# A change to a kernel

A Trainium2 kernel in raw Bass. Each change is traced through the code before it is run; then its result is given, and at the end why.

## The inputs

From the reference program:

~~~python
D_MODEL = 1024
BATCH = 1
SEQ = 128
DEPTH = 2
DEC_BATCH = 1
DEC_SEQ = 128
PAST_LEN = 128
GRID_W = 64
N_EVEN = (DEPTH + 1) // 2
N_ODD = DEPTH // 2
A_W = D_MODEL // 2
DH_A = 64
H_A = A_W // DH_A
NA_KH = 8
NA_KW = 16
QCB = 16
KCB = 32
NCB = GRID_W // QCB
B_W = D_MODEL // 2
DK = 128
DV = 128
H_B = B_W // DK
CONV_K = 3
CHUNK = 64
MIX_W = A_W + B_W
IN_COLS = 3 * A_W + 4 * B_W + 4 * H_B
POOL_WINDOWS = (2, 4, 8, 16)
POOL_G = D_MODEL // len(POOL_WINDOWS)
D_FF = 7 * D_MODEL // 2
N_EXP = 8
TOP_K = 2
EPS = 1e-6
NEG_INF = -1e30
kernel_name = 'hybrid_diffusion_prefix_step'
_drawn_inputs = setup_inputs
def setup_inputs(seed: int = 0) -> dict:
    key = jax.random.key(seed)
    keys = iter(jax.random.split(key, 40))
    def nrm(shape, scale):
        return jax.random.normal(next(keys), shape, jnp.float32) * scale
    d = D_MODEL
    dt = jnp.exp(jax.random.uniform(next(keys), (N_EVEN, 2, H_B), jnp.float32, math.log(1e-3), math.log(1e-1)))
    a_log = jnp.log(jax.random.uniform(next(keys), (N_EVEN, 2, H_B), jnp.float32, 1.0, 16.0))
    return {
        'x_prompt': nrm((BATCH, SEQ, d), 1.0),
        'x_sample': nrm((DEC_BATCH, DEC_SEQ, d), 1.0),
        'cache_k_ctx': nrm((DEC_BATCH, N_EVEN, PAST_LEN, H_A, DH_A), 1.0),
        'cache_v_ctx': nrm((DEC_BATCH, N_EVEN, PAST_LEN, H_A, DH_A), 1.0),
        'state_delta': nrm((DEC_BATCH, N_EVEN, 2, H_B, DK, DV), 0.1),
        'c': nrm((DEC_BATCH, d), 1.0),
        'c_ctx': nrm((d,), 1.0),
        'w_mod': nrm((DEPTH, d, 6 * d), 0.5 * d ** -0.5),
        'b_mod': nrm((DEPTH, 6 * d), 0.02),
        'norm_g': 1.0 + nrm((DEPTH, 2, d), 0.1),
        'final_g': 1.0 + nrm((d,), 0.1),
        'w_in': nrm((N_EVEN, d, IN_COLS), d ** -0.5),
        'conv_w': nrm((N_EVEN, CONV_K, 3 * B_W), CONV_K ** -0.5),
        'a_log': a_log,
        'dt_bias': dt + jnp.log(-jnp.expm1(-dt)),
        'rpb': nrm((N_EVEN, H_A, 2 * NA_KH - 1, 2 * NA_KW - 1), 0.1),
        'o_gain': 1.0 + nrm((N_EVEN, DV), 0.1),
        'w_out': nrm((N_EVEN, MIX_W, d), MIX_W ** -0.5),
        'ffn_gate': nrm((N_EVEN, d, D_FF), d ** -0.5),
        'ffn_up': nrm((N_EVEN, d, D_FF), d ** -0.5),
        'ffn_down': nrm((N_EVEN, D_FF, d), D_FF ** -0.5),
        'pool_w': nrm((N_ODD, len(POOL_WINDOWS), POOL_G, POOL_G), POOL_G ** -0.5),
        'pool_scale': 1.0 + nrm((N_ODD, d), 0.1),
        'w_router': nrm((N_ODD, d, N_EXP), d ** -0.5),
        'moe_gate': nrm((N_ODD, N_EXP, d, D_FF), d ** -0.5),
        'moe_up': nrm((N_ODD, N_EXP, d, D_FF), d ** -0.5),
        'moe_down': nrm((N_ODD, N_EXP, D_FF, d), D_FF ** -0.5),
    }
def setup_inputs(seed=0):
    import zlib
    import numpy as np
    out = dict(_drawn_inputs(seed))
    spreads = {}
    factors = {'rpb': 32.299, 'o_gain': 3.639, 'cache_k_ctx': 3.035}
    for name, (base, spread) in spreads.items():
        noise = np.random.default_rng([zlib.crc32(name.encode()), seed]).standard_normal(out[name].shape)
        drawn = base * np.exp(spread * noise) if base else spread * noise
        out[name] = __import__('jax').numpy.asarray(drawn.astype(out[name].dtype))
    for name, factor in factors.items():
        out[name] = (out[name] * factor).astype(out[name].dtype)
    return out
~~~

## The kernel

This version passes the check below. Parts that the changes do not touch are left out, as marked.

~~~python
from contextlib import ExitStack
import concourse.bass as bass
from concourse import mybir
F32 = mybir.dt.float32
R32 = mybir.dt.float32r
I32 = mybir.dt.int32
U32 = mybir.dt.uint32
BF16 = mybir.dt.bfloat16
ALU = mybir.AluOpType
ACT = mybir.ActivationFunctionType
AX = mybir.AxisListType
P = 128
D = 1024
KT = D // P
NB = 2
H_A, DH_A, A_W = 8, 64, 512
H_B, DK, B_W = 4, 128, 512
GRID_W = 64
NA_KW = 16
NROW = P // GRID_W
CONV_K = 3
# ... lines 22 to 28 left out
RAW = 6
# ... lines 30 to 33 left out
MOD_KT = 8
MOD_GROUPS = 6
WOUT = 14
FFN = 18
UNITS_E = 6 * NC
MOE = FFN + UNITS_E
# ... lines 40 to 44 left out
REGION = 3 * P
# ... lines 46 to 83 left out
assert PASS_UNITS % RING == 0 and PASS_PARTS % 4 == 0 and len(UNITS) == PASS_UNITS
def mods(g):
# ... lines 86 to 92 stand in the diff
MOE_N = len(ORDER)
assert MOE_N % RAW == 0 and UNITS_E % RAW == 0 and FFN % SPLIT == 0 and MOE % SPLIT == 0
WIN_ORDER = (("b", 3), ("b", 4), ("b", 5), ("aq", 0), ("ak", 1), ("av", 2), ("z", 6))
# ... lines 96 to 110 left out
def flat2(t):
    return t.rearrange("p a b -> p (a b)")
def rep(ap, axis, n):
    shape = list(ap.shape)
    shape.insert(axis, n)
    return ap.unsqueeze(axis).broadcast_to(shape)
def build(nc, x_prompt, x_sample, cache_k, cache_v, state0, c, c_ctx, w_mod, b_mod, norm_g, final_g,
# ... lines 118 to 121 left out
    with top:
# ... lines 123 to 125 left out
        rows_io = nc.dram_tensor("rows_io", (N_EXP * REGION, D), F32, kind="Internal").ap()
        gate_rows = nc.dram_tensor("gate_rows", (4, NB, D), F32, kind="Internal").ap()
        raw_full = [top.enter_context(nc.semaphore(f"raw_full{i}")) for i in range(RAW)]
        ps = top.enter_context(nc.psum_tensor("ps", [P, 8, 512], F32))
# ... lines 130 to 136 left out
        ab = sbuf(top, "ab", [NB, 16])
        alog = sbuf(top, "alog", [8])
        dtb = sbuf(top, "dtb", [8])
# ... lines 140 to 146 left out
        ident = sbuf(top, "ident", [P])
        ones = sbuf(top, "ones", [P])
        eps = sbuf(top, "eps", [1])
# ... lines 150 to 161 left out
        conv_cols = cols[:, 48:84].rearrange("p (i t) -> p i t", i=CONV_K)
        pscale_cols = cols[:, 84:92]
        mixer = ExitStack()
        tri = sbuf(mixer, "tri", [4, P])
        lev = sbuf(mixer, "lev", [LEVELS, 2, P], BF16)
        b_ch = sbuf(mixer, "b_ch", [12, 256])
        R = sbuf(mixer, "R", [16, P])
        qTA = R[:, 0:8].rearrange("p (a c) n -> p a (c n)", c=2)
        kTA = R[:, 8:16].rearrange("p (a c) n -> p a (c n)", c=2)
        vA = sbuf(mixer, "vA", [NB, 512])
        z = sbuf(mixer, "z", [NB, 512])
        y = sbuf(mixer, "y", [NB, D])
        bias = sbuf(mixer, "bias", [H_A, P])
        rev = sbuf(mixer, "rev", [P])
        kc = sbuf(mixer, "kc", [512])
        vc = sbuf(mixer, "vc", [512])
        kcT = sbuf(mixer, "kcT", [4, P])
        s0 = sbuf(mixer, "s0", [2, H_B, DK])
        w_ab = y[:, 0, 0:P].rearrange("p (k n) -> p k n", n=16)
        sm = sbuf(mixer, "sm", [24, 16])
# ... lines 182 to 189 left out
        T = [sbuf(work, f"T{i}", [16, P]) for i in range(7)]
        work.close()
        decay, attn, LT, CTa, X, XT, M1 = T
# ... lines 193 to 209 left out
        sg = sbuf(dense, "sg", [NB, 512])
# ... lines 211 to 257 left out
        picked = (spare[:, 0:2], spare[:, 2:4])
        late_row, late_col = band, tmp[:, 0].rearrange("p (v n) -> p v n", n=P)
# ... lines 260 to 269 stand in the diff
        def load(sp, s0, slot, src):
            sp.wait_ge(s["lo_ready"], s0 - RAW + 1)
            sp.dma_start(raw[:, slot % RAW], src).then_inc(raw_full[slot % RAW], 16)
        def load_unit(sp, unit, src):
# ... lines 274 to 277 left out
            dst = raw[:, n % RAW]
            if len(src.shape) == 4:
                dst = dst.rearrange("p (v j) n -> p v j n", v=2)
            sp.dma_start(dst, src).then_inc(raw_full[n % RAW], 16)
# ... lines 282 to 289 left out
        def unit_hi(act, i):
            n = AT["split", i]
            split_hi(act, i, n, i, n // RAW + 1)
        def unit_lo(dve, i):
            split_lo(dve, i, AT["split", i], i)
# ... lines 295 to 324 left out
        def _(sp):
# ... lines 326 to 343 left out
            def bias_loads():
                nh, nr, nd = rpb.shape[1:]
                for qr in range(NROW):
                    for kr in range(NROW):
                        src = bass.AP(tensor=rpb.tensor, offset=(nr // 2 + kr - qr) * nd + nd // 2 - (GRID_W - 1),
                                      ap=[[1, GRID_W], [nr * nd, nh], [1, GRID_W]])
                        fetch(bias[qr * GRID_W:(qr + 1) * GRID_W, :, kr * GRID_W:(kr + 1) * GRID_W], src, "bias_loaded")
            def mod_load(i):
                g, kt = i // MOD_KT, i % MOD_KT
                row = w_mod[g // 3].rearrange("(t p) n -> t p n", p=P)[kt]
                if g < 5:
                    first = (0, 2048, 4096, 1024, 3072)[g]
                    load_unit(sp, ("mod", i), row[:, first:first + 2048].rearrange("p (j n) -> p j n", n=512))
                else:
                    load_unit(sp, ("mod", i), row.rearrange("p (v j n) -> p v j n", j=2, n=512)[:, 0:6:5])
# ... lines 359 to 365 left out
            for i, (_, ch) in enumerate(WIN_ORDER):
# ... lines 367 to 369 left out
                    bias_loads()
                for h in range(2):
# ... lines 372 to 382 stand in the diff
            def swiglu(s0, slot0, gate, up, down):
                for k in range(4):
                    load(sp, s0 + k, slot0 + k, rows(gate if k < 2 else up, 4 * (k % 2), 0))
                with sp.Fori(1, NC) as cc:
                    m = s0 + 6 * cc - 2
                    for k in range(6):
                        src = (rows(gate if k < 2 else up, 4 * (k % 2), cc * 512) if k < 4 else
# ... lines 390 to 399 left out
            def row_load(p, i, e):
# ... lines 401 to 404 left out
                src = rows_io.rearrange("(e r) n -> e r n", r=REGION)[e, p * n:p * n + n]
# ... lines 406 to 468 left out
        def _(pool):
            steps = [0]
            def step(ins):
                steps[0] += 1
                ins.then_inc(s["pool_step"], 1)
                pool.wait_ge(s["pool_step"], steps[0])
# ... lines 475 to 486 left out
            pool.sem_inc(s["consts_ready"], 1)
# ... lines 488 to 504 left out
            for r in range(NROW):
                v = bias[r * GRID_W:(r + 1) * GRID_W].rearrange("p h (r c) -> p (h r) c", r=NROW)
                hi = GRID_W - NA_KW
                keep(v[:, :, 0:hi], [[0, H_A * NROW], [1, hi]], NA_KW // 2 - GRID_W + 1, 1, fill=NEG)
# ... lines 509 to 522 stand in the diff
                if l >= 3:
                    pool.wait_ge(s["m1_turned"], 4 * (l - 2))
                for b in range(NB):
                    pool.wait_ge(s["LT_saved"], b + 1)
                    nc.gpsimd.tensor_tensor(CT[(l - 1) % 2][:, 8 * b:8 * b + 8].rearrange("p (d h) n -> p d h n", d=2),
                                            LTd[:, 8 * b:8 * b + 8].rearrange("p (d h) n -> p d h n", d=2),
                                            rep(lev[:, l, :, 0:HB], 2, H_B), ALU.mult).then_inc(s["ct_ready"], 1)
            def mask_attn(b):
                pool.wait_ge(s["L_beta"], NB + b + 1)
                v = attn[:, 8 * b:8 * b + 8].rearrange("p (d h) n -> p d h n", d=2)
                nc.gpsimd.tensor_tensor(v, v, rep(tri[:, 0:2], 2, H_B), ALU.mult).then_inc(s["attn_masked"], 1)
            pool.wait_ge(s["L_masked"], 2)
# ... lines 535 to 639 left out
        def _(act):
            steps = [0]
            def step(ins):
                steps[0] += 1
                ins.then_inc(s["act_step"], 1)
                act.wait_ge(s["act_step"], steps[0])
# ... lines 646 to 649 left out
            def copy_rows(g, bank):
                act.wait_ge(s["mod_used"], MOD_KT * (g + 1))
                nc.scalar.activation(mrows[g], ps[:, bank, :], ACT.Copy).then_inc(s["mod_rows_copied"], 1)
# ... lines 653 to 662 left out
            def preload(func, i):
                nc.scalar.activation(junk[:, i:i + 1], eps[:, :], func)
            def modulate(m, i, hTf, hTh=None):
                for b in range(NB):
                    act.wait_ge(s["xn_turned"], 2 * m + b + 1)
                    for t in range(4, KT):
                        last = nc.scalar.activation(hTf[:, t, b * P:b * P + P], ps[:, 4 + 2 * b + t // 4, (t % 4) * P:(t % 4 + 1) * P],
                                                    ACT.Identity, scale=scp[:, i, t, b:b + 1],
                                                    bias=mcol[:, i // 2, 24 * (i % 2) + t, b:b + 1])
# ... lines 672 to 682 left out
            def copy_proj(i):
                kind, _ = WIN_ORDER[i]
                act.wait_ge(s["weights_used"], used(2 * i + 1))
                b0 = 4 * (i % 2)
                if kind == "b":
                    out, scale = b_ch[:, 4 * i:4 * i + 4], 1.0
                else:
                    out, scale = {"aq": (qTA, DH_A ** -0.5), "ak": (kTA, 1.0), "av": (vA, 1.0), "z": (z, 1.0)}[kind]
                    out = out[:, :, :]
                src = ps[:, b0:b0 + 2, :]
# ... lines 693 to 751 stand in the diff
            act.wait_ge(s["ktok_turned"], 1)
            nc.scalar.activation(b_ch[:, 8:10], ps[:, 6].rearrange("p (a n) -> p a n", a=2), ACT.Copy).then_inc(s["ktok_saved"], 1)
# ... lines 754 to 771 left out
            def save_xt(l, g):
# ... lines 773 to 778 left out
                else:
                    last = nc.scalar.activation(flat2(XTd[:, 4 * g:4 * g + 4]), ps[:, 2 + g % 2, 0:256], ACT.Copy)
                last.then_inc(s["xt_saved"], 1)
            def save_attn(b):
# ... lines 783 to 788 stand in the diff
                save_m1(l, 0)
# ... lines 790 to 798 left out
                if l == 0:
                    act.wait_ge(s["ks_turned"], 1)
# ... lines 801 to 963 left out
        def _(dve):
            steps = [0]
            VT = nc.vector.tensor_tensor
            def step(ins):
                steps[0] += 1
                ins.then_inc(s["dve_step"], 1)
                dve.wait_ge(s["dve_step"], steps[0])
# ... lines 971 to 973 left out
            nc.vector.tensor_copy(flat(bcol), ps[:, 6, 128:224]).then_inc(s["cols_saved"], 1)
            step(nc.vector.memset(cstat[:, :, :], 0.0))
            nc.vector.tensor_copy(cstat[:, :, 0:2], csil.rearrange("p (b k) -> p k b", b=NB)).then_inc(s["cols_saved"], 1)
            mcol_all = mcol.rearrange("p l k b -> p (l k) b")
            def save_cols(g, bank):
                dve.wait_ge(s["mod_cols_turned"], g + 1)
                first = (0, 16, 32, 56, 72, None)[g]
                cuts = (((slice(48, 56), slice(0, 2)), (slice(88, 96), slice(2, 4))) if g == 5 else
                        ((slice(first, first + 16), slice(0, 4)),))
                for cut, j in cuts:
                    last = VT(mcol_all[:, cut, :].rearrange("p (j t) b -> p j t b", t=4),
                              ps[:, bank, :].rearrange("p (t j w) -> p j t w", j=4, w=32)[:, j, :, 0:NB],
                              rep(flat(bcol)[:, cut].rearrange("p (j t) -> p j t", t=4), 3, NB), ALU.add)
                last.then_inc(s["mod_cols_saved"], 1)
            def scales(i, saved):
                dve.wait_ge(s["mod_cols_saved"], saved)
                c = 24 * (i % 2) + 8
                step(nc.vector.scalar_tensor_tensor(scp[:, i], mcol[:, i // 2, c:c + 8], 1.0,
                                                    rep(ng_cols[:, i], 2, NB), ALU.add, ALU.mult))
# ... lines 993 to 1000 left out
            def modulate(m, i, hTf, hTh=None, hTl=None):
# ... lines 1002 to 1008 left out
                for b in range(NB if hTh is not None else 0):
                    dve.wait_ge(s["h_hi_ready"], 2 * m + b + 1)
                    VT(hTl[:, :, b * P:b * P + P], hTf[:, :, b * P:b * P + P], hTh[:, :, b * P:b * P + P].bitcast(F32),
                       ALU.subtract).then_inc(s["h_lo_ready"], 1)
            norm(0)
            save_cols(0, 0)
            scales(0, 1)
            dve.sem_inc(s["scp_ready"], 1)
# ... lines 1017 to 1054 stand in the diff
                    last = VT(decay[:, cut], ps[:, 6 + d].rearrange("p (h n) -> p h n", n=P),
                              rep(sm[:, 10, cut], 2, P), ALU.subtract)
# ... lines 1057 to 1062 stand in the diff
            dve.wait_ge(s["consts_ready"], 3)
            for i in range(3):
                dve.wait_ge(s["scores_turned"], i + 1)
                nc.vector.tensor_reduce(mx[:, i], ps[:, 2 * i:2 * i + 2, :].rearrange("p a (c n) -> p (a c) n", n=P),
                                        AX.X, ALU.max).then_inc(s["mx_ready"], 1)
            dve.wait_ge(s["mx_ready"], 3)
            step(VT(mx[:, 3], mx[:, 1], mx[:, 2], ALU.max))
# ... lines 1070 to 1098 stand in the diff
                    last = VT(y[:, b, 0:512].rearrange("p (a r n) -> p a r n", r=2, n=DH_A)[:, :, par],
# ... lines 1100 to 1114 stand in the diff
            for strip in strips:
                for d in range(2):
# ... lines 1117 to 1120 left out
            VT(Xd, rep(ident_d, 1, 16), Xd, ALU.subtract).then_inc(s["xx_saved"], 4)
            def update_level(l):
                dve.wait_ge(s["xx_saved"], 4 * l + 4)
                for g in range(4):
                    cut = slice(4 * g, 4 * g + 4)
                    dve.wait_ge(s["xx_turned"], 4 * l + g + 1)
                    out = ps[:, 4 + g % 2, 0:256].rearrange("p (i n) -> p i n", n=HB)
                    if l < LAST:
                        VT(Xd[:, cut], Xd[:, cut], out, ALU.subtract).then_inc(s["xx_saved"], 1)
# ... lines 1130 to 1140 stand in the diff
                    cut = slice(8 * b + 4 * d, 8 * b + 4 * d + 4)
                    last = VT(attn[:, cut], bank(6 + b), decay[:, cut], ALU.mult)
                last.then_inc(s["L_beta"], 1)
            update_level(3)
            dve.wait_ge(s["ktok_saved"], 4)
            dve.wait_ge(s["g_ready"], 2)
# ... lines 1147 to 1382 left out
        def _(pe):
            MM = nc.tensor.matmul
            def turn(out, src, n=P):
                return nc.tensor.transpose(out, src, ident[0:n, 0:n])
# ... lines 1387 to 1391 left out
            def mod_product(i, bank):
                g, kt = i // MOD_KT, i % MOD_KT
                n = AT["mod", i]
                pe.wait_ge(raw_full[n % RAW], 16 * (n // RAW + 1))
                for j in range(4):
                    last = MM(ps[32 * j:32 * j + 32, bank, :], cstat[:, kt, :], raw[:, n % RAW, j, :],
                              start=kt == 0, stop=kt == MOD_KT - 1)
                last.then_inc(s["mod_used"], 1)
            def turn_cols(g, bank):
                pe.wait_ge(s["mod_rows_copied"], g + 1)
                for t in range(4):
                    last = turn(ps[:, bank, t * P:t * P + P], mrows[g][:, t * P:t * P + P])
                last.then_inc(s["mod_cols_turned"], 1)
# ... lines 1405 to 1411 left out
            for i in range(MOD_KT):
                mod_product(i, 0)
                if i == 5:
                    pe.wait_ge(s["cols_saved"], 1)
                    turn_xn(0, 0, xn0)
            turn_cols(0, 0)
            pe.wait_ge(s["small_loaded"], 64)
            pe.wait_ge(s["cols_saved"], 1)
            for b in range(NB):
                pe.wait_ge(s["hT_by_scalar"], b + 1)
                pe.wait_ge(s["hT_by_vector"], b + 1)
# ... lines 1423 to 1428 stand in the diff
                b0 = 4 * (i % 2)
                if i >= 2:
                    pe.wait_ge(s["proj_saved"], i - 1)
                for h in range(2):
# ... lines 1433 to 1437 left out
                    for q in range(4):
                        out = ps[:, b0 + q // 2, (q % 2) * 256:(q % 2 + 1) * 256]
                        for t in range(4):
                            kt = 4 * h + t
                            wh = w_hi[:, n % SPLIT, t, q * P:q * P + P]
                            MM(out, wh, hTh0[:, kt, :], start=kt == 0 and q % 2 == 0, stop=False)
                            MM(out, wh, hTl0[:, kt, :], start=False, stop=False)
# ... lines 1445 to 1467 stand in the diff
                        MM(ps[:, bank0 + par, :], rev[:, :], bias.rearrange("p (a r) n -> p r a n", r=2)[:, par], start=True, stop=False)
                for a in range(4):
                    for par in range(2):
                        rowsl = slice(64 * par, 64 * par + 64)
# ... lines 1472 to 1517 stand in the diff
                    cut = slice(h * DH_A, h * DH_A + DH_A)
                    last = MM(ps[:, b, cut], PT[b][:, at], vA[:, b, cut], start=True, stop=b == 0)
# ... lines 1520 to 1541 stand in the diff
                    pe.wait_ge(s["ktok_saved"], 2)
# ... lines 1543 to 1553 stand in the diff
            def m1(l, g):
# ... lines 1555 to 1587 left out
            def turn_attn(b):
                pe.wait_ge(s["attn_masked"], 2 + b)
                pe.wait_ge(s["attnT_saved" if b else "mod_cols_saved"], 1 if b else 4)
                for i in range(8 * b, 8 * b + 8):
                    last = turn(ps[:, 6 + (i % 8) // 4, (i % 4) * P:(i % 4 + 1) * P], attn[:, i])
# ... lines 1593 to 1598 stand in the diff
                m1(l, 1)
# ... lines 1600 to 1611 left out
                    xt(l, 1)
# ... lines 1613 to 1618 stand in the diff
                        for h in range(H_B):
                            last = MM(ps[:, 6 + b, h * P:h * P + P], tile(0, h, b), tile(1, h, b), start=True, stop=True)
                    last.then_inc(s["qk_turned"], 1)
                if l in (3, 4):
                    pe.wait_ge(s["L_beta"], 4)
# ... lines 1624 to 1896 left out
~~~

## The check

Each version is built for the chip and then run in the instruction-level simulator with its race detector on. The run must end, and the outputs must be finite and agree with the reference within bounds. A version can fail by a data race, a semaphore race, a deadlock, NaN or inf, wrong values, a read of memory that it has not written, or a refusal by the build. The simulator fills memory that was never written with NaN and refuses most reads of bytes that still belong to an earlier tile.

## Change 1, to the kernel above

~~~diff
--- before.py
+++ after.py
@@ -86,7 +86,7 @@
     return [("mod", MOD_KT * g + kt) for kt in range(MOD_KT)]
 def splits(a, b):
     return [("split", i) for i in range(a, b)]
-ORDER = (mods(0) + splits(0, WOUT) + mods(1) + mods(2) + splits(WOUT, WOUT + 2) + mods(3) + mods(4) + splits(WOUT + 2, MOE)
+ORDER = (mods(0) + splits(0, WOUT + 2) + mods(1) + mods(2) + mods(3) + mods(4) + splits(WOUT + 2, MOE)
          + mods(5))
 AT = {unit: n for n, unit in enumerate(ORDER)}
 FFN_N = AT["split", FFN]
@@ -260,10 +260,12 @@
         gate_half = (ring[1][:, 0:512], ring[1][:, 512:1024])
         bandr = hc.rearrange("p b (g n) -> p b g n", n=P)
         lg = tmp[:, 0, 0:256]
+        def conv_tmp(t):
+            return (X if t < 8 else XT)[:, 2 * (t % 8):2 * (t % 8) + 2]
         zeros = hm[:, 0]
         mrow0 = M1[:, 0:4].rearrange("p a n -> p (a n)")
-        mrow1 = CTa[:, 12:16].rearrange("p a n -> p (a n)")
-        mrows = (mrow0, mrow1, mrow1, mrow0, mrow0, sg[:, 0])
+        mrow1, mrow2 = flat2(R[:, 4:8]), flat2(R[:, 12:16])
+        mrows = (mrow0, mrow1, mrow2, mrow0, mrow0, sg[:, 0])
         block = top.enter_context(nc.Block())
         def flat(t):
             return t.rearrange("p a b -> p (a b)")
@@ -372,11 +374,9 @@
                     load_unit(sp, ("split", 2 * i + h), rows(w_in[0], 4 * h, ch * 512))
             def wout_load(i):
                 load_unit(sp, ("split", WOUT + i), rows(w_out[0], 4 * (i % 2), i // 2 * 512))
-            for i in range(MOD_KT, 3 * MOD_KT):
-                mod_load(i)
             for i in range(2):
                 wout_load(i)
-            for i in range(3 * MOD_KT, 5 * MOD_KT):
+            for i in range(MOD_KT, 5 * MOD_KT):
                 mod_load(i)
             for i in range(2, 4):
                 wout_load(i)
@@ -509,14 +509,13 @@
                 keep(v[:, :, NA_KW:], [[0, H_A * NROW], [-1, hi]], GRID_W - 1 + NA_KW // 2 - 1 - NA_KW, -1, fill=NEG)
             pool.sem_inc(s["consts_ready"], 1)
             pool.wait_ge(s["g_ready"], 2)
-            pool.wait_ge(s["proj_saved"], 7)
             nc.gpsimd.tensor_copy(attn[:, :, :], rep(sm[:, 8], 2, P)).then_inc(s["grep_ready"], 1)
+            pool.wait_ge(s["len_inverse"], 1)
+            nc.gpsimd.tensor_tensor(XT[:, 0:8], rep(ident[:, :], 1, 8), rep(sm[:, 17, 0:8], 2, P), ALU.mult)\
+                .then_inc(s["len_diag"], 1)
             pool.wait_ge(s["silu_z"], 1)
             nc.gpsimd.tensor_tensor(z.rearrange("p b (h v) -> p (b h) v", v=DK), z.rearrange("p b (h v) -> p (b h) v", v=DK),
                                     rep(ogain[:, :], 1, 8), ALU.mult).then_inc(s["grep_ready"], 1)
-            pool.wait_ge(s["len_inverse"], 1)
-            nc.gpsimd.tensor_tensor(LT[:, 0:8], rep(ident[:, :], 1, 8), rep(sm[:, 17, 0:8], 2, P), ALU.mult)\
-                .then_inc(s["len_diag"], 1)
             pool.wait_ge(s["scores_turned"], 2)
             nc.gpsimd.tensor_tensor(ident_d, ident[:, 0:HB], ident[:, HB:P], ALU.add).then_inc(s["attn_masked"], 1)
             def level_mask(l):
@@ -693,59 +692,84 @@
                 if kind not in ("av", "z"):
                     src = src.rearrange("p a (c n) -> p (a c) n", n=256)
                 nc.scalar.activation(out, src, ACT.Copy, scale=scale).then_inc(s["proj_saved"], 1)
-            for i in range(len(WIN_ORDER)):
-                unit_hi(act, 2 * i)
-                if i:
-                    copy_proj(i - 1)
-                unit_hi(act, 2 * i + 1)
-            copy_proj(len(WIN_ORDER) - 1)
-            act.wait_ge(s["soft_in"], 1)
-            act.wait_ge(s["small_loaded"], 64)
-            step(nc.scalar.activation(sm[:, 3], sm[:, 1], ACT.Exp, scale=-1.0))
-            nc.scalar.activation(sm[:, 5, 0:8], alog[:, :], ACT.Exp)
-            nc.scalar.activation(sm[:, 6], ab[:, :, 8:16], ACT.Tanh, scale=0.5)
-            nc.scalar.activation(sm[:, 4], sm[:, 3], ACT.Ln, bias=1.0).then_inc(s["softplus_l"], 1)
-            def conv_tmp(t):
-                return (LT if t < 8 else CTa)[:, 2 * (t % 8):2 * (t % 8) + 2]
-            for t in range(12):
-                nc.scalar.activation(conv_tmp(t), b_ch[:, t], ACT.Identity, scale=conv_cols[:, 1, t:t + 1])\
-                    .then_inc(s["conv_mid"], 1)
-            copy_rows(1, 7)
-            act.wait_ge(s["k_turned"], 1)
-            nc.scalar.activation(kcT[:, :, :], ps[:, 4].rearrange("p (a n) -> p a n", n=P), ACT.Copy).then_inc(s["k_saved"], 1)
-            nc.scalar.activation(kc[:, :], ps[:, 5], ACT.Copy).then_inc(s["k_saved"], 1)
-            act.wait_ge(s["k_saved"], 2)
-            act.dma_start(new_k[0, 0].rearrange("t h d -> t (h d)"), kc[:, :]).then_inc(s["kv_stored"], 16)
-            act.dma_start(new_v[0, 0].rearrange("t h d -> t (h d)"), vA[:, 0]).then_inc(s["kv_stored"], 16)
-            for j in range(3):
-                act.wait_ge(s["conv_sum"], 12 + 4 * j + 4)
-                nc.scalar.activation(b_ch[:, 4 * j:4 * j + 4], (LT[:, 8 * j:8 * j + 8] if j < 2 else CTa[:, 0:8])
+            def softplus_in():
+                act.wait_ge(s["soft_in"], 1)
+                act.wait_ge(s["small_loaded"], 64)
+                step(nc.scalar.activation(sm[:, 3], sm[:, 1], ACT.Exp, scale=-1.0))
+                nc.scalar.activation(sm[:, 5, 0:8], alog[:, :], ACT.Exp)
+                nc.scalar.activation(sm[:, 6], ab[:, :, 8:16], ACT.Tanh, scale=0.5)
+                nc.scalar.activation(sm[:, 4], sm[:, 3], ACT.Ln, bias=1.0).then_inc(s["softplus_l"], 1)
+            def conv_middle(j):
+                act.wait_ge(s["proj_saved"], j + 1)
+                for t in range(4 * j, 4 * j + 4):
+                    nc.scalar.activation(conv_tmp(t), b_ch[:, t], ACT.Identity, scale=conv_cols[:, 1, t:t + 1])\
+                        .then_inc(s["conv_mid"], 1)
+            def conv_silu(j):
+                act.wait_ge(s["conv_sum"], 8 * j + 8)
+                nc.scalar.activation(b_ch[:, 4 * j:4 * j + 4], (X[:, 8 * j:8 * j + 8] if j < 2 else XT[:, 0:8])
                                      .rearrange("p (a c) n -> p a (c n)", c=2), ACT.Silu).then_inc(s["conv_done"], 1)
-            nc.scalar.activation(z[:, :, :], z[:, :, :], ACT.Silu).then_inc(s["silu_z"], 1)
-            act.wait_ge(s["conv_done"], 3)
-            act.wait_ge(s["scores_turned"], 3)
-            nc.scalar.activation(R.rearrange("p (a c) n -> p a (c n)", c=2), b_ch[:, 0:8], ACT.Square).then_inc(s["sq_ready"], 1)
+            def decay_exp(b):
+                act.wait_ge(s["diff_ready"], b + 1)
+                nc.scalar.activation(decay[:, 8 * b:8 * b + 8], decay[:, 8 * b:8 * b + 8], ACT.Exp, scale=-1.0)\
+                    .then_inc(s["decay_ready"], 1)
+            unit_hi(act, 0)
+            unit_hi(act, 1)
+            unit_hi(act, 2)
+            softplus_in()
+            copy_proj(0)
+            unit_hi(act, 3)
+            conv_middle(0)
+            unit_hi(act, 4)
+            copy_proj(1)
+            unit_hi(act, 5)
+            conv_middle(1)
+            unit_hi(act, 6)
+            copy_proj(2)
+            unit_hi(act, 7)
+            conv_middle(2)
             act.wait_ge(s["gc_saved"], 1)
             nc.scalar.activation(sm[:, 12], sm[:, 10], ACT.Exp).then_inc(s["egc_ready"], 1)
             nc.scalar.activation(sm[:, 13], sm[:, 11], ACT.Exp).then_inc(s["kdf_ready"], 1)
+            unit_hi(act, 8)
+            copy_proj(3)
+            unit_hi(act, 9)
+            decay_exp(0)
+            unit_hi(act, 10)
+            copy_proj(4)
+            unit_hi(act, 11)
+            decay_exp(1)
+            for j in range(3):
+                conv_silu(j)
+            act.wait_ge(s["conv_done"], 3)
+            nc.scalar.activation(X.rearrange("p (a c) n -> p a (c n)", c=2), b_ch[:, 0:8], ACT.Square).then_inc(s["sq_ready"], 1)
+            unit_hi(act, 12)
+            copy_proj(5)
+            unit_hi(act, 13)
+            unit_hi(act, 14)
+            act.wait_ge(s["k_turned"], 1)
+            nc.scalar.activation(kcT[:, :, :], ps[:, 2].rearrange("p (a n) -> p a n", n=P), ACT.Copy).then_inc(s["k_saved"], 1)
+            nc.scalar.activation(kc[:, :], ps[:, 3], ACT.Copy).then_inc(s["k_saved"], 1)
+            act.wait_ge(s["ss_turned"], 1)
+            nc.scalar.activation(sm[:, 16], ps[:, 6, 0:16], ACT.Sqrt, bias=eps[:, 0:1]).then_inc(s["rq_ready"], 1)
+            unit_hi(act, 15)
+            act.wait_ge(s["k_saved"], 2)
+            act.wait_ge(s["proj_saved"], 6)
+            act.dma_start(new_k[0, 0].rearrange("t h d -> t (h d)"), kc[:, :]).then_inc(s["kv_stored"], 16)
+            act.dma_start(new_v[0, 0].rearrange("t h d -> t (h d)"), vA[:, 0]).then_inc(s["kv_stored"], 16)
+            copy_proj(6)
+            act.wait_ge(s["proj_saved"], 7)
+            nc.scalar.activation(z[:, :, :], z[:, :, :], ACT.Silu).then_inc(s["silu_z"], 1)
             PR = (X[:, 0:8], X[:, 8:16], XT[:, 0:8])
             PT = (M1[:, 0:8], M1[:, 8:16], XT[:, 8:16])
-            act.wait_ge(s["ss_turned"], 1)
-            nc.scalar.activation(sm[:, 16], ps[:, 6, 0:16], ACT.Sqrt, bias=eps[:, 0:1]).then_inc(s["rq_ready"], 1)
+            preload(ACT.Exp, 3)
+            copy_rows(1, 7)
             for i in range(3):
                 act.wait_ge(s["p_in"], i + 1)
                 nc.scalar.activation(PR[i], PR[i], ACT.Exp).then_inc(s["p_exp"], 1)
-            for b in range(NB):
-                act.wait_ge(s["diff_ready"], b + 1)
-                nc.scalar.activation(decay[:, 8 * b:8 * b + 8], decay[:, 8 * b:8 * b + 8], ACT.Exp, scale=-1.0)\
-                    .then_inc(s["decay_ready"], 1)
-            copy_rows(2, 7)
             for i in range(3):
                 act.wait_ge(s["p_turned"], i + 1)
                 nc.scalar.activation(PT[i].rearrange("p (a c) n -> p a (c n)", c=4), ps[:, 2 * i:2 * i + 2, :], ACT.Copy)\
                     .then_inc(s["pT_saved"], 1)
-            for i in range(WOUT, WOUT + 2):
-                unit_hi(act, i)
             act.wait_ge(s["v_turned"], 1)
             for b in range(NB):
                 nc.scalar.activation(flat2(R[:, 8 * b:8 * b + 4]), ps[:, 4 + b], ACT.Copy).then_inc(s["ktok_saved"], 1)
@@ -783,6 +807,7 @@
                 act.wait_ge(s["attn_turned"], b + 1)
                 nc.scalar.activation(attn[:, 8 * b:8 * b + 8].rearrange("p (a c) n -> p a (c n)", c=4), ps[:, 6:8, :], ACT.Copy)\
                     .then_inc(s["attnT_saved"], 1)
+            copy_rows(2, 7)
             for g in range(3):
                 save_xt(-1, g)
             for l in range(LAST + 1):
@@ -1017,38 +1042,33 @@
             modulate(0, 0, hTf0, hTh0, hTl0)
             dve.wait_ge(s["ab_turned"], 1)
             nc.vector.tensor_copy(ab.rearrange("p b n -> p (b n)"), ps[:, 2, 0:32]).then_inc(s["cols_saved"], 1)
-            for i in range(WOUT):
-                unit_lo(dve, i)
             def col(i):
                 return sm[:, i]
-            dve.wait_ge(s["small_loaded"], 64)
-            step(VT(col(0).rearrange("p (b n) -> p b n", b=NB), ab[:, :, 0:8], rep(dtb[:, :], 1, NB), ALU.add))
-            nc.vector.tensor_scalar(col(2), col(0), 0.0, None, ALU.max)
-            nc.vector.scalar_tensor_tensor(col(1), col(0), -1.0, col(0), ALU.mult, ALU.max).then_inc(s["soft_in"], 1)
-            dve.wait_ge(s["softplus_l"], 1)
-            dve.wait_ge(s["soft_in"], 1)
-            nc.vector.tensor_scalar(col(9), col(6), 0.5, 0.5, ALU.mult, ALU.add).then_inc(s["g_ready"], 1)
-            step(VT(col(7), col(2), col(4), ALU.add))
-            nc.vector.scalar_tensor_tensor(col(8).rearrange("p (b n) -> p b n", b=NB), col(7).rearrange("p (b n) -> p b n", b=NB),
-                                           -1.0, rep(sm[:, 5, 0:8], 1, NB), ALU.mult, ALU.mult).then_inc(s["g_ready"], 1)
-            def conv_tmp(t):
-                return (LT if t < 8 else CTa)[:, 2 * (t % 8):2 * (t % 8) + 2]
-            for tap in (0, 2):
-                for t in range(12):
-                    if tap == 0:
-                        dve.wait_ge(s["conv_mid"], t + 1)
-                    elif t == 0:
-                        dve.wait_ge(s["conv_sum"], 12)
-                    src = b_ch[:, t].rearrange("p (b n) -> p b n", b=NB)
-                    dst, src = ((conv_tmp(t)[:, :, 1:P], src[:, :, 0:P - 1]) if tap == 0 else
-                                (conv_tmp(t)[:, :, 0:P - 1], src[:, :, 1:P]))
-                    nc.vector.scalar_tensor_tensor(dst, src, conv_cols[:, tap, t:t + 1], dst, ALU.mult, ALU.add)\
-                        .then_inc(s["conv_sum"], 1)
-            save_cols(1, 7)
-            dve.wait_ge(s["gc_turned"], 1)
-            step(nc.vector.tensor_copy(col(10), ps[:, 6, 0:16]))
-            VT(col(11), ps[:, 6, 16:32], col(10), ALU.subtract).then_inc(s["gc_saved"], 1)
-            for b in range(NB):
+            def gates_in():
+                dve.wait_ge(s["small_loaded"], 64)
+                step(VT(col(0).rearrange("p (b n) -> p b n", b=NB), ab[:, :, 0:8], rep(dtb[:, :], 1, NB), ALU.add))
+                nc.vector.tensor_scalar(col(2), col(0), 0.0, None, ALU.max)
+                nc.vector.scalar_tensor_tensor(col(1), col(0), -1.0, col(0), ALU.mult, ALU.max).then_inc(s["soft_in"], 1)
+            def gates_out():
+                dve.wait_ge(s["softplus_l"], 1)
+                dve.wait_ge(s["soft_in"], 1)
+                nc.vector.tensor_scalar(col(9), col(6), 0.5, 0.5, ALU.mult, ALU.add).then_inc(s["g_ready"], 1)
+                step(VT(col(7), col(2), col(4), ALU.add))
+                nc.vector.scalar_tensor_tensor(col(8).rearrange("p (b n) -> p b n", b=NB), col(7).rearrange("p (b n) -> p b n", b=NB),
+                                               -1.0, rep(sm[:, 5, 0:8], 1, NB), ALU.mult, ALU.mult).then_inc(s["g_ready"], 1)
+            def conv_taps(j):
+                for tap in (0, 2):
+                    for t in range(4 * j, 4 * j + 4):
+                        if tap == 0:
+                            dve.wait_ge(s["conv_mid"], t + 1)
+                        elif t == 4 * j:
+                            dve.wait_ge(s["conv_sum"], 8 * j + 4)
+                        src = b_ch[:, t].rearrange("p (b n) -> p b n", b=NB)
+                        dst, src = ((conv_tmp(t)[:, :, 1:P], src[:, :, 0:P - 1]) if tap == 0 else
+                                    (conv_tmp(t)[:, :, 0:P - 1], src[:, :, 1:P]))
+                        nc.vector.scalar_tensor_tensor(dst, src, conv_cols[:, tap, t:t + 1], dst, ALU.mult, ALU.add)\
+                            .then_inc(s["conv_sum"], 1)
+            def decay_in(b):
                 dve.wait_ge(s["gcrow_turned"], b + 1)
                 for d in range(2):
                     cut = slice(8 * b + 4 * d, 8 * b + 4 * d + 4)
@@ -1057,6 +1077,39 @@
                 step(last)
                 nc.vector.tensor_scalar(decay[:, 8 * b:8 * b + 8], decay[:, 8 * b:8 * b + 8], 0.0, None, ALU.max)\
                     .then_inc(s["diff_ready"], 1)
+            unit_lo(dve, 0)
+            unit_lo(dve, 1)
+            gates_in()
+            unit_lo(dve, 2)
+            gates_out()
+            unit_lo(dve, 3)
+            conv_taps(0)
+            unit_lo(dve, 4)
+            unit_lo(dve, 5)
+            dve.wait_ge(s["gc_turned"], 1)
+            step(nc.vector.tensor_copy(col(10), ps[:, 6, 0:16]))
+            VT(col(11), ps[:, 6, 16:32], col(10), ALU.subtract).then_inc(s["gc_saved"], 1)
+            conv_taps(1)
+            unit_lo(dve, 6)
+            unit_lo(dve, 7)
+            conv_taps(2)
+            decay_in(0)
+            unit_lo(dve, 8)
+            unit_lo(dve, 9)
+            decay_in(1)
+            for i in range(10, WOUT + 1):
+                unit_lo(dve, i)
+            dve.wait_ge(s["rq_ready"], 1)
+            nc.vector.reciprocal(sm[:, 17], sm[:, 16]).then_inc(s["len_inverse"], 1)
+            dve.wait_ge(s["len_inverse"], 1)
+            VT(XT[:, 8:16], rep(ident[:, :], 1, 8), rep(sm[:, 17, 8:16], 2, P), ALU.mult).then_inc(s["len_diag"], 1)
+            unit_lo(dve, WOUT + 1)
+            dve.wait_ge(s["len_turned"], 1)
+            qv = b_ch[:, 0:4].rearrange("p a (c n) -> p (a c) n", n=P)
+            kv = b_ch[:, 4:8].rearrange("p a (c n) -> p (a c) n", n=P)
+            inv = ps[:, 4:8, :].rearrange("p a (c n) -> p (a c) n", n=P)
+            nc.vector.scalar_tensor_tensor(qv, qv, DK ** -0.5, inv[:, 0:8], ALU.mult, ALU.mult).then_inc(s["qn_ready"], 1)
+            VT(kv, kv, inv[:, 8:16], ALU.mult).then_inc(s["kn_ready"], 1)
             PR = (X[:, 0:8], X[:, 8:16], XT[:, 0:8])
             mx = sm[:, 18:21].rearrange("p a (c n) -> p (a c) n", n=8)
             den = sm[:, 21:23].rearrange("p a (c n) -> p (a c) n", n=8)
@@ -1070,29 +1123,27 @@
             for i in range(3):
                 VT(PR[i], ps[:, 2 * i:2 * i + 2, :].rearrange("p a (c n) -> p (a c) n", n=P),
                    rep(mx[:, 0 if i == 0 else 3], 2, P), ALU.subtract).then_inc(s["p_in"], 1)
-            dve.wait_ge(s["rq_ready"], 1)
-            nc.vector.reciprocal(sm[:, 17], sm[:, 16]).then_inc(s["len_inverse"], 1)
-            dve.wait_ge(s["len_inverse"], 1)
-            VT(LT[:, 8:16], rep(ident[:, :], 1, 8), rep(sm[:, 17, 8:16], 2, P), ALU.mult).then_inc(s["len_diag"], 1)
             for i in range(3):
                 dve.wait_ge(s["p_exp"], i + 1)
                 last = nc.vector.tensor_reduce(den[:, i], PR[i], AX.X, ALU.add)
             step(last)
             step(VT(den[:, 1], den[:, 1], den[:, 2], ALU.add))
             step(nc.vector.reciprocal(den[:, 0:2], den[:, 0:2]))
-            save_cols(2, 7)
-            scales(1, 3)
+            save_cols(1, 7)
             dve.wait_ge(s["p_turned"], 3)
             dve.wait_ge(s["decay_ready"], 2)
             for b in range(NB):
                 cut = slice(8 * b, 8 * b + 8)
                 VT(X[:, cut], decay[:, cut], rep(sm[:, 9, cut], 2, P), ALU.mult).then_inc(s["L_beta"], 1)
-            dve.wait_ge(s["len_turned"], 1)
-            qv = b_ch[:, 0:4].rearrange("p a (c n) -> p (a c) n", n=P)
-            kv = b_ch[:, 4:8].rearrange("p a (c n) -> p (a c) n", n=P)
-            inv = ps[:, 4:8, :].rearrange("p a (c n) -> p (a c) n", n=P)
-            VT(kv, kv, inv[:, 8:16], ALU.mult).then_inc(s["kn_ready"], 1)
-            nc.vector.scalar_tensor_tensor(qv, qv, DK ** -0.5, inv[:, 0:8], ALU.mult, ALU.mult).then_inc(s["qn_ready"], 1)
+            def bank(i):
+                return ps[:, i].rearrange("p (h n) -> p h n", n=P)
+            dve.wait_ge(s["L_beta"], 2)
+            for b in range(NB):
+                dve.wait_ge(s["qk_turned"], b + 1)
+                for d in range(2):
+                    cut = slice(8 * b + 4 * d, 8 * b + 4 * d + 4)
+                    last = VT(CTa[:, cut], bank(6), X[:, cut], ALU.mult)
+                last.then_inc(s["L_masked"], 1)
             for b in range(NB):
                 dve.wait_ge(s["o_turned"], b + 1)
                 for par in range(2):
@@ -1100,15 +1151,6 @@
                               ps[:, b].rearrange("p (a r n) -> p a r n", r=2, n=DH_A)[:, :, par],
                               rep(den[:, b, 4 * par:4 * par + 4], 2, DH_A), ALU.mult)
                 last.then_inc(s["oa_ready"], 1)
-            def bank(i):
-                return ps[:, i].rearrange("p (h n) -> p h n", n=P)
-            dve.wait_ge(s["L_beta"], 2)
-            for b in range(NB):
-                dve.wait_ge(s["qk_turned"], b + 1)
-                for d in range(2):
-                    cut = slice(8 * b + 4 * d, 8 * b + 4 * d + 4)
-                    last = VT(CTa[:, cut], bank(b), X[:, cut], ALU.mult)
-                last.then_inc(s["L_masked"], 1)
             def by_dir(t):
                 return t.rearrange("p (b d h) n -> p b d h n", b=NB, d=2)
             dve.wait_ge(s["L_masked"], 2)
@@ -1130,11 +1172,10 @@
                     else:
                         part = strips[g % 2]
                         nc.vector.tensor_scalar(LT[part, cut, strips[1 - g % 2]], out[part], -1.0, None, ALU.mult).then_inc(s["xx_saved"], 1)
-            update_level(0)
-            unit_lo(dve, WOUT)
-            update_level(1)
-            unit_lo(dve, WOUT + 1)
-            update_level(2)
+            save_cols(2, 7)
+            scales(1, 3)
+            for l in range(3):
+                update_level(l)
             dve.wait_ge(s["qk_turned"], 3)
             for b in range(NB):
                 for d in range(2):
@@ -1423,6 +1464,36 @@
                 for t in range(KT):
                     last = MM(ps[:, 2, 16 * b:16 * b + 16], hTf0[:, t, b * P:b * P + P], w_ab[:, t, :], start=t == 0, stop=t == KT - 1)
             last.then_inc(s["ab_turned"], 1)
+            def cumulate():
+                pe.wait_ge(s["g_ready"], 2)
+                pe.wait_ge(s["consts_ready"], 2)
+                g3 = sm[:, 8].rearrange("p (b d h) -> p b d h", b=NB, d=2)
+                o3 = ps[:, 6, 0:16].rearrange("p (b d h) -> p b d h", b=NB, d=2)
+                for d in range(2):
+                    MM(o3[:, :, d], tri[:, 1 - d], g3[:, :, d], start=True, stop=True)
+                MM(ps[:, 6, 16:32], ones[:, :], sm[:, 8], start=True, stop=True).then_inc(s["gc_turned"], 1)
+            def spread_rows(b):
+                pe.wait_ge(s["grep_ready"], 1)
+                pe.wait_ge(s["gc_saved"], 1)
+                if b:
+                    pe.wait_ge(s["diff_ready"], b)
+                for i in range(8):
+                    last = MM(ps[:, 6 + i // 4, (i % 4) * P:(i % 4 + 1) * P], attn[:, 8 * b + i], tri[:, 1 - i // 4], start=True, stop=True)
+                last.then_inc(s["gcrow_turned"], 1)
+            def lengths_and_keys():
+                pe.wait_ge(s["sq_ready"], 1)
+                pe.wait_ge(s["diff_ready"], 2)
+                for i in range(16):
+                    last = MM(ps[:, 6, i:i + 1], X[:, i], ones[:, 0:1], start=True, stop=True)
+                last.then_inc(s["ss_turned"], 1)
+                pe.wait_ge(s["cache_loaded"], 48)
+                pe.wait_ge(s["cols_saved"], 3)
+                pe.wait_ge(s["proj_saved"], 5)
+                for i in range(4):
+                    turn(ps[:, 2, i * P:i * P + P], kc[:, i * P:i * P + P])
+                for i in range(4):
+                    last = turn(ps[:, 3, i * P:i * P + P], kTA[:, i, 0:P])
+                last.then_inc(s["k_turned"], 1)
             pe.wait_ge(s["h_lo_ready"], 2)
             pe.wait_ge(s["mod_cols_saved"], 1)
             for i, (kind, _) in enumerate(WIN_ORDER):
@@ -1445,23 +1516,12 @@
                             last = MM(out, w_lo[:, n % SPLIT, t, q * P:q * P + P], hTh0[:, kt, :], start=False,
                                       stop=kt == KT - 1 and q % 2 == 1)
                     last.then_inc(s["weights_used"], 1)
-            pe.wait_ge(s["proj_saved"], 7)
-            pe.wait_ge(s["cols_saved"], 3)
-            pe.wait_ge(s["cache_loaded"], 48)
-            for i in range(4):
-                turn(ps[:, 4, i * P:i * P + P], kc[:, i * P:i * P + P])
-            for i in range(4):
-                last = turn(ps[:, 5, i * P:i * P + P], kTA[:, i, 0:P])
-            last.then_inc(s["k_turned"], 1)
-            for i in range(MOD_KT, 2 * MOD_KT):
-                mod_product(i, 7)
-            pe.wait_ge(s["g_ready"], 2)
-            pe.wait_ge(s["consts_ready"], 2)
-            g3 = sm[:, 8].rearrange("p (b d h) -> p b d h", b=NB, d=2)
-            o3 = ps[:, 6, 0:16].rearrange("p (b d h) -> p b d h", b=NB, d=2)
-            for d in range(2):
-                MM(o3[:, :, d], tri[:, 1 - d], g3[:, :, d], start=True, stop=True)
-            MM(ps[:, 6, 16:32], ones[:, :], sm[:, 8], start=True, stop=True).then_inc(s["gc_turned"], 1)
+                if i == 1:
+                    cumulate()
+                if i in (2, 3):
+                    spread_rows(i - 2)
+                if i == 5:
+                    lengths_and_keys()
             def scores(q_blk, kT, k0, bank0, biased):
                 if biased:
                     for par in range(2):
@@ -1472,46 +1532,41 @@
                         last = MM(ps[:, bank0 + par, a * P:a * P + P], qTA[rowsl, a, q_blk * P:q_blk * P + P],
                                   kT[rowsl, a, k0:k0 + P], start=not biased, stop=not biased or a == 3)
                 last.then_inc(s["scores_turned"], 1)
+            pe.wait_ge(s["len_diag"], 2)
+            pe.wait_ge(s["proj_saved"], 6)
+            for i in range(4):
+                last = MM(ps[:, 4 + i, :], ones[:, :], XT[:, 4 * i:4 * i + 4].rearrange("p a n -> p (a n)"), start=True, stop=True)
+            last.then_inc(s["len_turned"], 1)
+            pe.wait_ge(s["proj_saved"], 7)
             scores(0, kTA, 0, 0, False)
-            turn_cols(1, 7)
             pe.wait_ge(s["consts_ready"], 3)
+            pe.wait_ge(s["k_saved"], 2)
             scores(1, kTA, P, 2, True)
-            pe.wait_ge(s["k_saved"], 2)
+            pe.wait_ge(s["qn_ready"], 1)
             scores(1, kcT, 0, 4, False)
-            pe.wait_ge(s["grep_ready"], 1)
-            pe.wait_ge(s["gc_saved"], 1)
-            pe.wait_ge(s["mod_cols_saved"], 2)
-            for b in range(NB):
-                if b:
-                    pe.wait_ge(s["diff_ready"], b)
-                for i in range(8):
-                    last = MM(ps[:, 6 + i // 4, (i % 4) * P:(i % 4 + 1) * P], attn[:, 8 * b + i], tri[:, 1 - i // 4], start=True, stop=True)
-                last.then_inc(s["gcrow_turned"], 1)
-            pe.wait_ge(s["sq_ready"], 1)
-            pe.wait_ge(s["diff_ready"], 2)
-            for i in range(2 * MOD_KT, 2 * MOD_KT + 2):
-                mod_product(i, 7)
-            for i in range(16):
-                last = MM(ps[:, 6, i:i + 1], R[:, i], ones[:, 0:1], start=True, stop=True)
-            last.then_inc(s["ss_turned"], 1)
-            for i in range(2 * MOD_KT + 2, 3 * MOD_KT):
+            def tile(i, h, b):
+                return b_ch[:, 4 * i + h, b * P:b * P + P]
+            def key_products(b):
+                for h in range(H_B):
+                    last = MM(ps[:, 6, h * P:h * P + P], tile(1, h, b), tile(1, h, b), start=True, stop=True)
+                last.then_inc(s["qk_turned"], 1)
+            pe.wait_ge(s["kn_ready"], 1)
+            key_products(0)
+            for i in range(MOD_KT, 2 * MOD_KT):
                 mod_product(i, 7)
             PR = (X[:, 0:8], X[:, 8:16], XT[:, 0:8])
             PT = (M1[:, 0:8], M1[:, 8:16], XT[:, 8:16])
-            pe.wait_ge(s["p_exp"], 3)
             for i in range(3):
+                pe.wait_ge(s["p_in"], 3)
+                pe.wait_ge(s["p_exp"], i + 1)
                 for h in range(8):
                     last = turn(ps[:, 2 * i + h // 4, (h % 4) * P:(h % 4 + 1) * P], PR[i][:, h])
                 last.then_inc(s["p_turned"], 1)
-            turn_cols(2, 7)
-            pe.wait_ge(s["mod_cols_saved"], 3)
-            pe.wait_ge(s["len_diag"], 2)
-            for i in range(4):
-                if i == 2:
-                    pe.wait_ge(s["pT_saved"], 3)
-                last = MM(ps[:, 4 + (i + 2) % 4, :], ones[:, :], LT[:, 4 * ((i + 2) % 4):4 * ((i + 2) % 4) + 4].rearrange("p a n -> p (a n)"),
-                          start=True, stop=True)
-            last.then_inc(s["len_turned"], 1)
+            turn_cols(1, 7)
+            pe.wait_ge(s["mod_cols_saved"], 2)
+            for i in range(2 * MOD_KT, 2 * MOD_KT + 2):
+                mod_product(i, 7)
+            pe.wait_ge(s["pT_saved"], 3)
             for b in range(NB):
                 for h in range(H_A):
                     at = 4 * (h % 2) + h // 2
@@ -1520,22 +1575,12 @@
                     if b:
                         last = MM(ps[:, b, cut], PT[2][:, at], vc[:, cut], start=False, stop=True)
                 last.then_inc(s["o_turned"], 1)
-            def tile(i, h, b):
-                return b_ch[:, 4 * i + h, b * P:b * P + P]
-            pe.wait_ge(s["kn_ready"], 1)
-            pe.wait_ge(s["qn_ready"], 1)
-            pe.wait_ge(s["oa_ready"], 2)
-            for b in range(NB):
-                for h in range(H_B):
-                    last = MM(ps[:, b, h * P:h * P + P], tile(1, h, b), tile(1, h, b), start=True, stop=True)
-                last.then_inc(s["qk_turned"], 1)
             for b in range(NB):
                 for h in range(H_B):
                     last = turn(ps[:, 4 + b, h * P:h * P + P], tile(2, h, b))
             last.then_inc(s["v_turned"], 1)
-            for h in range(H_B):
-                last = turn(ps[:, 6, h * P:h * P + P], tile(1, h, 0))
-            last.then_inc(s["ktok_turned"], 1)
+            pe.wait_ge(s["L_masked"], 1)
+            key_products(1)
             for b in range(NB):
                 pe.wait_ge(s["L_masked"], b + 1)
                 if b:
@@ -1543,11 +1588,13 @@
                 for i in range(8 * b, 8 * b + 8):
                     last = turn(ps[:, 2 + i // 4, (i % 4) * P:(i % 4 + 1) * P], CTa[:, i])
                 last.then_inc(s["L_turned"], 1)
-            pe.wait_ge(s["ktok_saved"], 3)
-            for d in range(2):
-                for h in range(H_B):
-                    last = MM(ps[:, 6 + d, h * P:h * P + P], tile(1, h, 1), s0[:, d, h], start=True, stop=True)
-            last.then_inc(s["ks_turned"], 1)
+                if b == 0:
+                    mod_product(2 * MOD_KT + 2, 7)
+            for h in range(H_B):
+                last = turn(ps[:, 6, h * P:h * P + P], tile(1, h, 0))
+            last.then_inc(s["ktok_turned"], 1)
+            for i in range(2 * MOD_KT + 3, 3 * MOD_KT):
+                mod_product(i, 7)
             pe.wait_ge(s["LT_saved"], 3)
             def block(bank, g, i, strip):
                 return ps[strip, bank + g % 2, (i % 4) * HB:(i % 4 + 1) * HB]
@@ -1593,6 +1640,8 @@
                 last.then_inc(s["attn_turned"], 1)
             for g in range(3):
                 xt(-1, g)
+            turn_cols(2, 7)
+            pe.wait_ge(s["oa_ready"], 2)
             for l in range(LAST + 1):
                 m1(l, 0)
                 xt(l - 1, 3)
@@ -1613,6 +1662,13 @@
                 xx(l, 3)
                 if l < LAST:
                     xt(l, 2)
+                if l == 0:
+                    pe.wait_ge(s["ktok_saved"], 3)
+                    pe.wait_ge(s["mod_cols_saved"], 3)
+                    for d in range(2):
+                        for h in range(H_B):
+                            last = MM(ps[:, 6 + d, h * P:h * P + P], tile(1, h, 1), s0[:, d, h], start=True, stop=True)
+                    last.then_inc(s["ks_turned"], 1)
                 if l == 1:
                     pe.wait_ge(s["ktok_saved"], 4)
                     for b in range(NB):
~~~

### Trace

1. Hunks in order.
- ORDER: splits 14 and 15 move ahead of mods 1 to 4.
- Names: `conv_tmp` moves from LT/CTa to X/XT; `mrow1`, `mrow2` become R[:,4:8] and R[:,12:16].
- SP: wout 0,1, then mods 8..39.
- Pool: the `proj_saved` 7 wait goes; the diagonals move to XT[:,0:8], ahead of the z scaling.
- ACT: gates, conv, decay, squares (now in X) and key copies are interleaved with `unit_hi`; `preload(ACT.Exp, 3)` is new; `copy_rows(2,7)` goes after the attn saves.
- DVE: the same interleave; lengths come before the softmax; CTa products read bank 6 only; `save_cols(2,7)` precedes the levels.
- PE: `cumulate`, `spread_rows`, `lengths_and_keys` sit inside the projections; key products use bank 6 twice; state products move into level 0.

2. Ring. Split i has n=8+i, so split 15 is n=23. Mod 8 is n=24, slot 0, after n=18, split 10. Mods 8..13 reuse the slots of splits 10..15, all hi/lo split before PE's mod products. Split 16 is n=56, as before. SP issues in ORDER.

3. Can SP starve Pool's bias work while PE waits in `spread_rows(0)` for `grep_ready`? PE stops after i=2, with splits 0..5 used. ACT reaches `unit_hi` 7 and DVE `unit_lo` 7 before `decay_in(0)`. Split 13 replaces split 7 in the ring, so all fourteen window loads can be issued. Wherever `bias_loads()` sits in that loop, it is issued. No cycle.

4. Projection queues, first trips. DVE does lo 0, lo 1, then `soft_in`. ACT does hi 0..2, the softplus chain, then `copy_proj(0)`. DVE does lo 2, then g_ready 2. PE i=1 needs no proj_saved, so `cumulate` follows it with both gates reachable. Its bank 6 result is read by DVE before `spread_rows(0)`, which waits `gc_saved`. The middle: `spread_rows(1)` waits diff_ready 1, set by `decay_in(0)`, which needs only the first spread. PE i=3 needs lo 6 and 7, both before that wait on DVE. PE i=4 needs lo 8 and 9, before `decay_in(1)`. ACT's `decay_exp(1)` follows hi 11, while `decay_in(1)` needs no hi beyond 9. FFN and MOE being multiples of SPLIT leaves it hidden; the order above holds even with two slots.

5. The last trips: ACT puts hi 12..14 before `k_turned`; PE's `lengths_and_keys` after i=5 needs sq_ready, diff_ready 2, proj_saved 5, all earlier on ACT or DVE. With two slots hi 14 needs split 12 used, in i=6; that product needs hi 12 and lo 12, already queued ahead, and `lengths_and_keys` does not need hi 14. DVE lo 14 needs only hi 14. Closed.

6. Conv counts. `conv_taps(j)` gives eight increments. Tap 2 waits 8j+4; Silu waits 8j+8: 8, 16, 24. `conv_middle(j)` waits proj_saved j+1, and each of its four ACT instructions increments conv_mid. The square overwrites X after `conv_done` 3, so Silu has read X and XT.

7. Is it safe to write X, XT, decay and attn during projections? T is allocated, `work.close()` releases it, and the lines that then reuse that space are left out. g_ready follows `ab_turned`, so anything alive only through the ab product is finished. Operands hTh0/hTl0 live until i=6. The change moves the temporaries off LT and CTa and leaves their first new writes after PE's last projection, which fits those two being the aliases, but the printed lines cannot prove it. No printed conflict.

8. PSUM. Even projections use banks 0,1, odd ones 4,5. Banks 2,3 take keys after cols_saved 3, when ab has left bank 2. Length products go to 4..7 after proj_saved 6; bank 6's Sqrt read precedes len_diag. `qn_ready` closes DVE's read of banks 4,5 before the cache scores, and `kn_ready` closes 6,7 before key product 0 and mod products in 7. Scores 0,1 wait proj_saved 7; scores 2,3 wait k_saved 2. Bank collisions, which the Trainium skill's PSUM page makes an error per bank and quadrant, do not arise here.

9. Softmax. `p_turned` 0 writes banks 0,1 after p_in 3, so DVE has finished all six score banks. PR[2] replaces XT[:,0:8] after len_turned. PT[2] replaces XT[:,8:16] after PE read it. PT[0] over M1 comes after the old mrow0 was turned.

10. mrow1 overlaps qTA a=2,3. `copy_rows(1,7)` waits mod_used 16; those products follow all scores on PE, and the TensorE page states that matmuls complete in program order. mrow2 overlaps kTA and is later still. The value transposes save to R[:,0:4] and R[:,8:12], disjoint from both rows.

11. Key products both use bank 6: the second waits L_masked 1, after DVE has read the first. DVE waits qk_turned 1 then 2 before o_turned; PE issues o before key product 1 and does not need oa_ready there. ktok overwrites bank 6 after L_masked 2. mod 18..23 stay in bank 7. The oa_ready 2 wait before the levels protects banks 0,1.

12. `save_cols(2,7)` blocks DVE before level 0. PE's `turn_cols(2,7)` follows `xt(-1,0..2)`; ACT runs `copy_rows(2,7)` before those saves, needing mod_used 24, issued before LT_saved 3. DVE's initial xx_saved 4 precedes. So mod_cols_saved 3 arrives without a cycle.

13. State products now come after `xt(0,2)`. Could ACT's `ks_turned` wait precede saves PE needs for it? ACT has nine hidden lines between `save_m1(l, 0)` and that wait, room for the level's saves. If xt saves followed the wait, PE would block; the deciding lines are left out. Banks 6,7 are free: ktok_saved 3 and mod_cols_saved 3 are waited. Level 1 waits ktok_saved 4 before reusing them.

14. Smaller places: `preload(ACT.Exp, 3)` writes junk column 3, whose width is left out. Pool's new operands are all SBUF. Pool's XT write follows rq_ready through len_inverse. `new_v` waits proj_saved 6, the av copy.

15. No printed line yields a fault. The riskiest access is the reused mrow1 inside qTA, closed by `act.wait_ge(s["mod_used"], MOD_KT * (g + 1))`. Residual risk lies in hidden aliases of T and in ACT's level 0 order. The forecast is a pass.

Verdict before the run: it passes the check (chance of passing: 72 in 100).

### Result

The version failed with a data race.

~~~text
RaceCondition: Single-core race (core 0)
READ(ab) without proper synchronization with prior op WRITE(ab) which is DVE instruction #21, but this READ is only synchronized with DVE instructions through #18.
Prior Instruction I-4701 : DVE TensorCopy wait:S[ab_turned]>=1 out=[dt.float32@ab_set:[[32, 128], [1, 32]]] in=[dt.float32@ps_set+1024:[[4096, 128], [1, 32]]]  update:S[cols_saved]++1
Current Instruction I-4707 : DVE TensorTensor wait:S[small_loaded]>=64 out=[dt.float32@sm_set:[[384, 128], [1, 16]]] in=[dt.float32@ab_set:[[32, 128], [16, 2], [1, 8]], dt.float32@dtb_set:[[8, 128], [0, 2], [1, 8]]] op=AluOpType.add  update:S[dve_step]++1
~~~

## Trying a fix

The prior op is DVE #21, the copy of bank 2 into `ab`, with `cols_saved` as its update. The current op is the first `VT` of `gates_in`, which reads `ab` while DVE is synchronized only through #18. Its one printed wait, `small_loaded` 64, concerns loads. Before the change fourteen `unit_lo` calls stood between copy and read, and waits in them likely covered #21; the new order leaves only `unit_lo(dve, 0)` and `unit_lo(dve, 1)`. A repair must make DVE wait for the copy's own increment. The printed increments are `bcol`, `cstat`, then `ab`, so the count is 3, the one PE also uses before it reuses bank 2. A wait in `gates_in` keeps the interleave. The other printed DVE dependencies moved earlier, `conv_taps`, `decay_in` and the lengths, have their own waits or steps.

~~~diff
--- before.py
+++ after.py
@@ -1046,4 +1046,5 @@
                 return sm[:, i]
             def gates_in():
+                dve.wait_ge(s["cols_saved"], 3)
                 dve.wait_ge(s["small_loaded"], 64)
                 step(VT(col(0).rearrange("p (b n) -> p b n", b=NB), ab[:, :, 0:8], rep(dtb[:, :], 1, NB), ALU.add))
~~~

The third `cols_saved` increment comes with completion of the `ab` copy, issued earlier on the same queue, so the wait orders the read and cannot close a cycle. ACT's `Tanh` read of `ab` follows through `soft_in`. No count or space changes. The remaining risk is a second fault hidden by this early stop: aliases of the early-written `X`, `attn` and `decay`, or the order of ACT's saves in level 0. A pass is somewhat more likely than not. Chance of passing: 66 in 100.

The patched version passed the check.

The run confirms that waiting for the `ab` copy's own increment ends the race and that no later fault fails the check; the patched version was not run on a chip. The patch cures the fault and keeps the whole interleave: the copy stands ahead on the same queue, so no printed overlap is given up. That waits in the moved `unit_lo` calls once covered the copy stays a guess at left-out lines. The try says that a repair must wait for the copy's own increment, which is too strict: a wait for any signal that is ordered after the copy's completion would also serve.

## Why change 1 failed

The deciding rule comes from the message: queue order on DVE does not order a read after a write, so a completion wait or an explicit drain must. A wait on `small_loaded` says nothing about a DVE result. Before the change, the later `unit_lo` calls likely gave that order through PE, by waits in unprinted lines.

On a chip the harm is unclear (not run). The Trainium skill's VectorE page says that the DRAIN does not make a same-engine read-after-write safe, but also that one intervening DVE op removed the staleness in its measurements; here the `unit_lo` work lies between.

The trace in hindsight. Step 4 gives the order "DVE does lo 0, lo 1, then `soft_in`" rightly but stopped short there. It treated the DVE sequence as a matter of reachable waits and never asked who writes `ab` and what tells the reader that the write has finished. Step 8 used `cols_saved` 3 only for bank 2, so the semaphore that closes the gap was in hand but applied to PE alone. The patched version passes with that same count waited for on DVE.

Step 1 also misplaces `copy_rows(2, 7)`: the new line follows the definition of `save_attn`, not its calls, so it runs before the attn saves; the failure does not turn on this.

The printed code gave the warning, though the waits inside the two remaining `unit_lo` calls are left out and only the run shows that they do not cover the copy: the copy ends in `.then_inc(s["cols_saved"], 1)`, and the removed lines `for i in range(WOUT):` and `unit_lo(dve, i)` used to stand before the gate inputs. DVE code elsewhere waits on its own results through `step` or a semaphore, as `gates_out()` does with `soft_in`.

Step 15 was wrong at "No printed line yields a fault" and in its forecast of a pass: it ranked the `mrow1` reuse as riskiest while a missing wait stood at the start of the new interleave. The counts of steps 2 and 6 hold: n=24 for mod 8, n=56 for split 16, and conv sums 8, 16, 24.

To carry over. When a change moves a VectorE or ScalarE read closer to the write on the same engine that it depends on, find the completion wait or explicit drain that covers that write, since queue order alone does not count and removed work in between may have carried the only waits.
